# A change to a kernel

A Trainium2 kernel in raw Bass. Each change is traced through the code before it is run; then its result is given, and at the end why.

## The inputs

From the reference program:

~~~python
D_MODEL = 1024
BATCH = 1
SEQ = 256
DEPTH = 2
GRID_W = 64
CTX_LEN = 256
M_HEADS = 4
M_DQK = 128
M_DV = 256
M_CHUNK = 64
M_QK = M_HEADS * M_DQK
M_V = M_HEADS * M_DV
M_GATES = 2 * 2 * M_HEADS
A_HEADS = 8
A_KV_HEADS = 2
A_GROUP = A_HEADS // A_KV_HEADS
A_HD = 128
A_Q = A_HEADS * A_HD
A_KV = A_KV_HEADS * A_HD
Q_BLOCK = 128
ROPE_THETA = 10000.0
C_WIDTH = D_MODEL
CONV_K = 3
D_FF = 4 * D_MODEL
N_MOD = 6
EPS = 1e-6
COL_SIZES = (M_QK, M_QK, M_V, M_V, M_GATES, A_Q, A_KV, A_KV, C_WIDTH, C_WIDTH, C_WIDTH, D_MODEL, D_MODEL, D_MODEL)
IN_COLS = sum(COL_SIZES)
kernel_name = 'hybrid_mlstm_gqa_shortconv_prefix_block'
_drawn_inputs = setup_inputs
def setup_inputs(seed: int = 0) -> dict:
    key = jax.random.key(seed)
    ks = jax.random.split(key, 24)
    nrm = jax.random.normal
    f32 = jnp.float32
    ib = 0.1 * nrm(ks[8], (DEPTH, 2, 1, M_HEADS), f32)
    fb = 3.0 + jnp.linspace(0.0, 3.0, M_HEADS, dtype=f32)[None, None, None, :] + 0.1 * nrm(ks[9], (DEPTH, 2, 1, M_HEADS), f32)
    return {
        'x': nrm(ks[0], (BATCH, SEQ, D_MODEL), f32),
        'c': nrm(ks[1], (BATCH, D_MODEL), f32),
        'ctx': nrm(ks[2], (BATCH, CTX_LEN, D_MODEL), f32),
        'c_ctx': nrm(ks[3], (D_MODEL,), f32),
        'w_ada': nrm(ks[4], (DEPTH, D_MODEL, N_MOD * D_MODEL), f32) * (0.5 * D_MODEL ** -0.5),
        'b_ada': 0.02 * nrm(ks[5], (DEPTH, N_MOD * D_MODEL), f32),
        'norm1': 1.0 + 0.05 * nrm(ks[6], (DEPTH, D_MODEL), f32),
        'norm2': 1.0 + 0.05 * nrm(ks[7], (DEPTH, D_MODEL), f32),
        'w_in': nrm(ks[10], (DEPTH, D_MODEL, IN_COLS), f32) * D_MODEL ** -0.5,
        'mlstm_gate_b': jnp.concatenate([ib, fb], axis=2),
        'mlstm_norm': 1.0 + 0.05 * nrm(ks[11], (DEPTH, M_V), f32),
        'q_norm': 1.0 + 0.05 * nrm(ks[12], (DEPTH, A_HD), f32),
        'k_norm': 1.0 + 0.05 * nrm(ks[13], (DEPTH, A_HD), f32),
        'conv_w': nrm(ks[14], (DEPTH, CONV_K, C_WIDTH), f32) * CONV_K ** -0.5,
        'w_proj_m': nrm(ks[15], (DEPTH, M_V, D_MODEL), f32) * M_V ** -0.5,
        'w_proj_a': nrm(ks[16], (DEPTH, A_Q, D_MODEL), f32) * A_Q ** -0.5,
        'w_proj_c': nrm(ks[17], (DEPTH, C_WIDTH, D_MODEL), f32) * C_WIDTH ** -0.5,
        'w_out': nrm(ks[18], (DEPTH, D_MODEL, D_MODEL), f32) * D_MODEL ** -0.5,
        'w_up': nrm(ks[19], (DEPTH, D_MODEL, D_FF), f32) * D_MODEL ** -0.5,
        'w_down': nrm(ks[20], (DEPTH, D_FF, D_MODEL), f32) * D_FF ** -0.5,
        'final_norm': 1.0 + 0.05 * nrm(ks[21], (D_MODEL,), f32),
    }
def setup_inputs(seed=0):
    import zlib
    import numpy as np
    out = dict(_drawn_inputs(seed))
    spreads = {}
    factors = {'mlstm_norm': 8.0, 'q_norm': 8.0, 'k_norm': 8.0}
    for name, (base, spread) in spreads.items():
        noise = np.random.default_rng([zlib.crc32(name.encode()), seed]).standard_normal(out[name].shape)
        drawn = base * np.exp(spread * noise) if base else spread * noise
        out[name] = __import__('jax').numpy.asarray(drawn.astype(out[name].dtype))
    for name, factor in factors.items():
        out[name] = (out[name] * factor).astype(out[name].dtype)
    return out
~~~

## The kernel

This version passes the check below. Parts that the changes do not touch are left out, as marked.

~~~python
from contextlib import ExitStack
import numpy as np
import concourse.bass as bass
from concourse import mybir
F32 = mybir.dt.float32
F32R = mybir.dt.float32r
ALU = mybir.AluOpType
ACT = mybir.ActivationFunctionType
AX = mybir.AxisListType.X
P = 128
D = 1024
KT = D // P
DEPTH = 2
CTX = 256
LAT = 256
TOK = CTX + LAT
TT = TOK // P
GRID_W = 64
MH, MQK, MV = 4, 128, 256
AH, AKV, AHD = 8, 2, 128
CONV_K = 3
FF = 4 * D
PC = 256
NB = PC // P
NC = D // PC
# ... lines 26 to 32 stand in the diff
WARM = 2
KEEP = 2
SIZES = dict(mq=512, mk=512, mv=1024, mo=1024, mg=16, aq=1024, ak=256, av=256, cu=D, cb=D, cc=D, g0=D, g1=D, g2=D)
# ... lines 36 to 77 left out
C_AT = 2 * (NC - 1)
# ... lines 79 to 99 left out
    at, res = 0, []
# ... lines 101 to 113 left out
    for l, m, kind, v in ((0, 2, "sum", 2), (0, 3, "sum", 2), (0, 4, "sum", 2), (0, 5, "pe", 2), (1, 0, "sum", 2),
                          (1, 1, "sum", 2), (1, 2, "sum", 1), (1, 3, "sum", 1), (1, 4, "pe", 2), (1, 5, "pe", 2)):
        groups.append(dict(kind=kind, v=v, pieces=[(l, m, c) for c in range(NC)]))
# ... lines 117 to 134 left out
def make_plan():
# ... lines 136 to 141 left out
    def panel(kind, l, c, b=0, k="panel"):
# ... lines 143 to 146 left out
    def step(k, l, **kw):
        plan.append(dict(k=k, l=l, **kw))
    def later(at, k, l=0, **kw):
# ... lines 150 to 156 left out
        for wait, k in ((1, "adarow"), (2, "adaturn"), (2, "modulation")):
# ... lines 158 to 169 left out
        for i, at in enumerate(sums):
# ... lines 171 to 175 left out
        panel(kind, l, c, b, k="part")
        plan[-1]["kts"] = (a, e)
    def head(kind, l, c, b=0):
# ... lines 179 to 187 left out
    for l in range(DEPTH):
        more = l < DEPTH - 1
# ... lines 190 to 289 left out
        for i in range(AH + 2):
# ... lines 291 to 294 left out
            if i == 1 and not more:
                part(kind, l, c, b, 0, KH)
                step("qss", l, j=4)
            panel(kind, l, c, b)
            if i >= 2:
# ... lines 300 to 310 stand in the diff
            for n in range(FIRST_PAIRS):
                at = count["panel"] + 4 * n
# ... lines 313 to 378 left out
    for st in plan:
# ... lines 380 to 383 left out
    for i, st in enumerate(plan):
# ... lines 385 to 397 left out
    for st in plan:
# ... lines 399 to 407 left out
        elif k in ("apply", "normed"):
# ... lines 409 to 483 left out
        elif k in ("scores", "probs"):
# ... lines 485 to 489 left out
PLAN, NPANELS = make_plan()
PANELS = [st for st in PLAN if st["k"] == "panel"]
def panel_no(kind, l, c, b=0):
    return next(st["p"] for st in PANELS if (st["kind"], st["l"], st["c"], st["b"]) == (kind, l, c, b))
def trunk(nc, x, c, ctx_in, c_ctx, w_ada, b_ada, norm1, norm2, w_in, gate_b, mnorm, qnorm, knorm, conv_w,
          w_pm, w_pa, w_pc, w_out, w_up, w_down, fnorm, consts, out):
    ctx = ExitStack()
    with ctx:
        place = {}
        base = (nc.sbuf_base + 63) // 64 * 64
        def at(name, shape, dt, offset):
            return nc.alloc_sbuf_tensor_at(name, shape, dt, offset=base + offset)
# ... lines 502 to 520 left out
        G = o
        merged = at("merged", [P, KT, TOK], F32, o); o += K16
        panel_bytes = KT * PC * 4
        T = G + K16
# ... lines 525 to 535 left out
        sig_o = at("sig_o", [P, 2, NB, TOK], F32, T + 26688)
        y_tmp = at("y_tmp", [P, NB, TOK], F32, T + 34944)
        junk = at("junk", [P, MV], F32, T + 39040)
        g_col = at("g_col", [P, 4, TT, 8], F32, T + 40320)
        mstat = at("mstat", [P, TT, 6], F32, T + 40832)
        mss = at("mss", [P, TT], F32, T + 40960)
        mrs = at("mrs", [P, TT], F32, T + 41024)
# ... lines 543 to 554 stand in the diff
        n_sq = at("n_sq", [P, 2, 2, TOK], F32, T)
        n_sum = at("n_sum", [P, TOK], F32, T + 8192)
        n_t = at("n_t", [P, 2, TOK], F32, T + 10240)
        n_h = at("n_h", [P, 4, TOK], F32, T + 14336)
        f_out = at("f_out", [P, 2, D], F32, T + 22528)
        x_nat = at("x_nat", [P, 2, D], F32, G)
        g_nat = at("g_nat", [P, D], F32, G + 8192)
        fn_nat = at("fn_nat", [P, D], F32, G + 12288)
# ... lines 563 to 569 stand in the diff
        mean_h, eps = (small[:, i:i + 1] for i in range(1, 3))
        mean_at = [small[:, 35 - tt:39 - tt] for tt in range(TT)]
# ... lines 572 to 574 left out
        q_sd, q_rs = small[:, 16:24], small[:, 24:32]
        pars = [at(f"pars{i}", [P, P if i < 2 else 16], F32, o + 512 * i) for i in range(3)]; o += 1120
# ... lines 577 to 583 stand in the diff
        c2 = c_wide[:, :, C_AT:C_AT + 2]
        c2e = at("c2e", [P, KT, 2], F32, o); o += 64
# ... lines 586 to 595 left out
        pp = ctx.enter_context(nc.psum_tensor("pp", [P, 2, NB, TOK], F32))
        pc = ctx.enter_context(nc.psum_tensor("pc", [P, 4, TOK], F32))
        def sem(name):
            return ctx.enter_context(nc.semaphore(name))
# ... lines 600 to 611 left out
        s_raw = [sem(f"raw_loaded{i}") for i in range(RAW)]
# ... lines 613 to 615 left out
        panel_done = sem("panel_done")
        slot_free = [sem(f"slot_free{i}") for i in range(2)]
        full = [sem(f"bank_full{i}") for i in range(4)]
# ... lines 619 to 681 left out
        aqk_in = sem("aqk_copied")
        qsq_ready = sem("q_squares_ready")
# ... lines 684 to 689 stand in the diff
        pT_ready = sem("pT_ready")
        ya_ready = sem("ya_ready")
# ... lines 692 to 707 left out
        def cols(l):
            return slice(0, TOK) if l < DEPTH - 1 else slice(CTX, TOK)
# ... lines 710 to 717 left out
        def panel_source(st):
            kind, l, c, b = st["kind"], st["l"], st["c"], st["b"]
            if halved(st):
                ch, kh = divmod(c, 2)
                w, at_ = (w_down[l][b * D:(b + 1) * D, :], 0) if kind == "down" else (w_in[l], COL["mv"])
                return w[kh * (D // 2):(kh + 1) * (D // 2), :].rearrange("(k p) n -> p k n", p=P)[
                    :, :, at_ + ch * (D // 2):at_ + (ch + 1) * (D // 2)]
            if kind in COL:
                w, at_ = w_in[l], COL[kind]
            elif kind == "gate":
                w, at_ = w_in[l], COL[f"g{b}"]
            elif kind == "proj":
                w, at_ = (w_pm, w_pa, w_pc)[b][l], 0
            elif kind == "wo":
                w, at_ = w_out[l], 0
            elif kind == "up":
                w, at_ = w_up[l], b * D
            else:
                w, at_ = w_down[l][b * D:(b + 1) * D, :], 0
# ... lines 737 to 742 left out
        def ada_finished(eng, a):
            if ADA[a]["last"]:
                b, n = ada_bank[a]
                eng.wait_ge(full[b], n + 1)
            else:
                eng.wait_ge(ada_done, sum(not ADA[q]["last"] for q in range(a + 1)))
        qk_order = [st["j"] for st in PLAN if st["k"] == "qrot" and st["l"] == 0]
# ... lines 750 to 753 left out
        for st in PLAN:
# ... lines 755 to 785 left out
        def operand(st):
# ... lines 787 to 790 left out
            if kind == "wo":
# ... lines 792 to 794 left out
            n = 2 if kind == "up" else 1
            return hH, hL, h_ready, lambda kt: h_no[l, n] + kt + 1
# ... lines 797 to 802 stand in the diff
            b, n = u
            eng.wait_ge(full[b], n + 1)
            return pc[:, b, :]
        dchain = sem("vector_chain")
        def norm_cols(st):
            only_latent = st["l"] == DEPTH or (st["l"] == DEPTH - 1 and st["n"] == 2)
            return slice(CTX, TOK) if only_latent else slice(0, TOK)
        block = ctx.enter_context(nc.Block())
        @block.sync
        def _(sp):
            def load_ada(a):
# ... lines 814 to 817 left out
                if a >= FILL_N2[0]:
# ... lines 819 to 822 left out
                    elif home[0] == "Y":
                        sp.wait_ge(panel_done, panel_no("proj", l, NC - 1, 2) + 1)
                    else:
                        sp.wait_ge(panel_done, panel_no("up", 0, NC - 1, FF // D - 1) + 1)
                at_ = (q["m"] * NC + q["c"]) * PC
                sp.dma_start(ada_w[home][:, :, :], w_ada[q["l"]].rearrange("(k p) n -> p k n", p=P)[:, :, at_:at_ + PC]
                             ).then_inc(s_ada[home], 16)
            def load_pair(n):
# ... lines 831 to 839 left out
                at_ = (q["m"] * NC + 2 * q["j"]) * PC
                sp.dma_start(pair_w[q["home"]][:, :, :], w_ada[q["l"]].rearrange("(k p) n -> p k n", p=P)[:, :, at_:at_ + 2 * PC]
                             ).then_inc(s_pair[q["home"]], 16)
            def load_panel(p):
# ... lines 844 to 849 left out
                sp.dma_start(wide(to) if halved(PANELS[p]) else to, panel_source(PANELS[p])).then_inc(s_raw[p % RAW], 16)
# ... lines 851 to 862 left out
            for st in PLAN:
# ... lines 864 to 874 left out
                if st["k"] == "gate_nat":
                    sp.wait_ge(h_ready, h_no[DEPTH - 1, "m", NC - 1] + 1)
                    sp.dma_start(g_nat[:, :], b_ada[DEPTH - 1, 5 * D:6 * D].partition_broadcast(P)).then_inc(s_nat, 16)
# ... lines 878 to 885 left out
                if p >= 2:
                    if p >= RAW:
                        sp.wait_ge(panel_done, p - RAW + 1)
# ... lines 889 to 896 left out
        def _(pe):
# ... lines 898 to 902 left out
            def filled(ins, u):
                ins.then_inc(full[u[0]], 1)
            high_of = {h_ready: hH_ready, y_ready: yH_ready}
            def run_sums(st):
# ... lines 907 to 927 left out
                if not end:
                    last.then_inc(panel_done, 1)
            def run_heads(two):
# ... lines 931 to 933 left out
                hi, lo, ready, need = operand(two[0])
# ... lines 935 to 945 left out
            def run_values(st):
# ... lines 947 to 949 left out
                for tt in range(TT):
                    slot = (p - kh + tt // 2) % 2
                    if kh == 0 and tt % 2 == 0:
                        pe.wait_ge(slot_free[slot], (p + tt // 2) // 2)
                    dst, ts_ = pp[:, slot, tt % 2, :], slice(tt * P, (tt + 1) * P)
# ... lines 955 to 964 left out
                last.then_inc(panel_done, 1)
            def run_panel(st, kts=slice(0, KT)):
                p, kind, l = st["p"], st["kind"], st["l"]
                slot = p % 2
# ... lines 969 to 974 left out
                if p >= 2 and kts.start == 0:
                    pe.wait_ge(slot_free[slot], p // 2)
# ... lines 977 to 983 left out
                hi, lo, ready, need = operand(st)
                if kind == "av":
# ... lines 986 to 988 left out
                    for tt in range(TT):
                        dst = pp[:, slot, tt // 2, (tt % 2) * PC:(tt % 2 + 1) * PC]
# ... lines 991 to 1036 left out
            for st in PLAN:
# ... lines 1038 to 1093 left out
                elif k == "turn_nat":
                    half = st["half"]
                    pe.wait_ge(x_ready, x_no[l, "wo", 0, 2 * half + 1] + 1)
# ... lines 1097 to 1110 left out
                elif k == "ada":
# ... lines 1112 to 1117 left out
                    at_ = C_AT - 2 * i
# ... lines 1119 to 1245 left out
                elif k == "qrot":
# ... lines 1247 to 1252 left out
                    for b_ in range(NB):
                        src = k_a[:, b_, CTX:TOK] if j == 0 else q_a[:, 2 * (j - 1) + b_, CTX:TOK]
                        last = pe.matmul(b[:, b_ * LAT:(b_ + 1) * LAT], rot, src, start=True, stop=True)
                    filled(last, u[0])
# ... lines 1257 to 1274 stand in the diff
                    pe.wait_ge(p_ready, l * AH + h + 1)
                    for i in range(2):
# ... lines 1277 to 1282 left out
                    if 2 in u:
                        b = claim(u[2])
                        for kt in range(2):
                            for qt in range(2):
                                last = pe.transpose(b[:, kt * 256 + qt * P:kt * 256 + (qt + 1) * P],
                                                    pr[:, 2 * TOK + qt * CTX + kt * P:2 * TOK + qt * CTX + (kt + 1) * P],
                                                    ident)
                        filled(last, u[2])
                elif k == "attend":
                    h = st["h"]
                    kv = h // (AH // AKV)
                    pe.wait_ge(pT_ready, l * AH + h + 1)
# ... lines 1295 to 1308 stand in the diff
                p = st["p"]
                if p:
                    raw_arrived(act, p)
                if p >= HIGH:
                    act.wait_ge(panel_done, p - HIGH + 1)
                for a in (0, KH):
# ... lines 1315 to 1320 stand in the diff
            n_norm = n_hf = 0
            for l in range(DEPTH):
# ... lines 1323 to 1328 left out
            for st in PLAN:
# ... lines 1330 to 1337 left out
                elif k == "first_rest":
                    act.wait_ge(s_tables, 16)
                    act.activation(one_row[:, :], con[:, CONST_COLS - 16:CONST_COLS - 8], ACT.Copy).then_inc(one_row_ready, 1)
# ... lines 1341 to 1348 left out
                elif k == "first_mean":
                    act.wait_ge(s_const, 4)
                    act.wait_ge(xsq_ready, TT)
# ... lines 1352 to 1358 stand in the diff
                    ts_ = slice(0, TOK) if kind in ("mk", "ak") else cols(l)
                    src = pp[:, slot, :, ts_]
                    if kind in ("mk", "mq"):
                        act.wait_ge(panel_done, p + 1)
                        w = 1 if kind == "mk" else 0
                        act.activation(qk[:, 2 * c_:2 * c_ + 2, w, ts_], src, ACT.Copy,
                                       scale=1.0 if w else float(MQK) ** -0.5).then_inc(mqk_ready, 1)
                        act.wait_ge(mqk_ready, 4 * l + (c_ + 1 if w else 3 + c_))
                        act.sem_inc(slot_free[slot], 1)
                    elif kind == "mo":
                        act.wait_ge(panel_done, p + 1)
                        act.activation(sig_o[:, c_ % 2, :, ts_], src, ACT.Tanh, scale=0.5).then_inc(so_exp, 1)
                        act.wait_ge(so_exp, l * MH + c_ + 1)
                        act.sem_inc(slot_free[slot], 1)
                    elif kind in ("ak", "aq"):
                        j = 0 if kind == "ak" else c_ + 1
                        n = l * 5 + j + 1
                        dst = k_a[:, :, ts_] if kind == "ak" else q_a[:, 2 * c_:2 * c_ + 2, ts_]
                        act.wait_ge(panel_done, p + 1)
                        g = ROW_QN if j else ROW_KN
                        if j:
                            bk, un = next(q for q in PLAN if q["k"] == "qss" and q["l"] == l and q["j"] == j - 1)["u"][0]
                            act.wait_ge(full[bk], un + 1)
                        act.activation(q_sq[:, :, ts_], src, ACT.Square).then_inc(qsq_ready, 1)
                        act.activation(dst, src, ACT.Copy, scale=pars[l][:, g:g + 1]).then_inc(aqk_in, 1)
                        act.wait_ge(qsq_ready, n)
                        act.wait_ge(aqk_in, n)
                        act.sem_inc(slot_free[slot], 1)
                    elif kind == "gate":
                        n = (l * 3 + b_) * NC + c_
                        act.wait_ge(panel_done, p + 1)
# ... lines 1390 to 1393 left out
                        act.sem_inc(slot_free[slot], 1)
                    elif kind == "cc":
                        act.wait_ge(panel_done, p + 1)
                        if c_:
                            act.wait_ge(cu_ready, l * NC + c_)
                        act.activation(c_sb[:, :, ts_], src, ACT.Copy).then_inc(cc_ready, 1)
                        act.wait_ge(cc_ready, l * NC + c_ + 1)
                        act.sem_inc(slot_free[slot], 1)
                    elif kind == "cu":
# ... lines 1403 to 1405 left out
                        sg = slice(0, 2) if l < DEPTH - 1 else slice(1, 2)
# ... lines 1407 to 1412 stand in the diff
                        act.wait_ge(panel_done, p + 1)
# ... lines 1414 to 1417 left out
                        act.sem_inc(slot_free[slot], 1)
                        y_high(no, y_tmp[:, :, ts_], slice(2 * c_, 2 * c_ + 2), ts_)
                elif k == "squares":
# ... lines 1421 to 1428 left out
                    elif j == 1 and n_norm:
                        act.wait_ge(full[mean_use[n_norm - 1][0]], mean_use[n_norm - 1][1] + 1)
                    elif j >= 2:
                        act.wait_ge(sq_used, 5 * n_norm + 2 * j - 3)
                    if j == NC - 1:
                        act.activation(n_sq[:, 1, 0, ts_], xT[:, KT - 2, ts_], ACT.Square).then_inc(sq_half, 1)
# ... lines 1435 to 1440 stand in the diff
                    t0 = norm_cols(st).start // P
# ... lines 1442 to 1444 left out
                    b = bank(act, u["ss"])
                    act.activation(n_sd[:, t0:TT], b[:, t0:TT], ACT.Sqrt, bias=eps).then_inc(sd_ready, 1)
# ... lines 1447 to 1495 left out
                elif k == "apply":
                    ts_ = slice(0, TOK) if not (l == DEPTH - 1 and st["n"] == 2) else cols(l)
                    j = st["j"]
                    if j == 0 and st["n"] == 2:
                        act.wait_ge(panel_done, panel_no("wo", l, NC - 1) + 1)
                    elif j == 0 and l:
                        act.wait_ge(panel_done, panel_no("up", l - 1, NC - 1, 3) + 1)
# ... lines 1503 to 1515 left out
                elif k == "gate_w":
                    act.wait_ge(s_wg, 80 * (l + 1))
                    act.wait_ge(wgz_ready, l + 1)
                    act.activation(wg[:, :, 0:16], w_gate[:, :, :], ACT.Copy).then_inc(wgH_ready, 1)
# ... lines 1520 to 1524 left out
                elif k == "gate_e":
# ... lines 1526 to 1528 left out
                    for i, n in enumerate(("M_run", "M_back")):
                        act.activation(M_parts[i][0:8, :], rows[n][0:8, :], ACT.Copy).then_inc(MH_ready, 1)
                    act.activation(four[64:72, :], four[64:72, :], ACT.Exp).then_inc(eexp_ready, 1)
                elif k == "weigh":
                    h = st["h"]
                    act.wait_ge(gc_ready, l + 1)
                    if h:
                        bk, un = list(next(q for q in PLAN if q["k"] == "value" and q["l"] == l and q["h"] == h - 1)["u"].values())[-1]
                        act.wait_ge(full[bk], un + 1)
# ... lines 1538 to 1545 left out
                elif k in ("value", "norm_h"):
# ... lines 1547 to 1555 left out
                    act.activation(mrs[:, min(tts):TT], mss[:, min(tts):TT], ACT.Sqrt, scale=1.0 / MV, bias=eps).then_inc(mrs_ready, 1)
# ... lines 1557 to 1568 left out
                elif k == "scores":
                    h = st["h"]
                    act.wait_ge(nb_ready, l * AH + h + 1)
                    for qt in range(2):
                        b = bank(act, u[qt])
                        act.activation(pr[:, qt * TOK:(qt + 1) * TOK], b[:, :], ACT.Exp, bias=anb[:, qt:qt + 1],
                                       scale=q_sc[:, h, qt:qt + 1], accum_out=asum[:, qt:qt + 1]).then_inc(p_exp, 1)
                    if 2 in u:
                        b = bank(act, u[2])
                        for qt in range(2):
# ... lines 1579 to 1584 stand in the diff
                    act.activation(q_a[:, h, cols(l)], b[:, cols(l)], ACT.Copy).then_inc(free[u[0][0]], 1)
                elif k == "ysplit":
                    j = st["j"]
                    no = y_no[l, "a", j]
                    bk, un = next(q for q in PLAN if q["k"] == "attend" and q["l"] == l and q["h"] == 2 * j + 1)["u"][0]
                    act.wait_ge(free[bk], un + 1)
                    act.wait_ge(panel_done, panel_no("proj", l, NC - 1, 0) + 1)
                    act.activation(yH[:, 2 * j:2 * j + 2, cols(l)], q_a[:, 2 * j:2 * j + 2, cols(l)],
                                   ACT.Copy).then_inc(yH_ready, 1)
                elif k == "msplit":
                    j = st["j"]
                    act.wait_ge(m_ready, (l * 3 + 2) * NC + j + 1)
# ... lines 1597 to 1602 stand in the diff
            for a, e in ((0, 1), (1, 2), (2, 34)):
                pool.memset(ones_wide[:, a:e], float(a == 1)).then_inc(ones_ready, 1)
# ... lines 1605 to 1610 left out
            def first_rest():
                ks = slice(0, 2)
                pool.wait_ge(wH_ready, 1)
                pool.tensor_tensor(wL[:, 0, ks, :], raw[:, 0, ks, :], wH[:, 0, ks, :].bitcast(F32),
                                   ALU.subtract).then_inc(wL0_ready, 1)
# ... lines 1616 to 1621 stand in the diff
                if k == "panel":
                    kind, c_, b_ = st["kind"], st["c"], st["b"]
                    ts_ = cols(l)
                    if kind == "proj":
# ... lines 1626 to 1632 left out
                    elif kind == "cc" and c_ == 0:
                        pool.wait_ge(y_ready, y_no[l, "a", 3] + 1)
                        pool.wait_ge(panel_done, panel_no("gate", l, 1, 1) + 1)
                        pool.memset(c_u[:, :, :, 0:1], 0.0).then_inc(cpad, 1)
                        pool.memset(c_u[:, :, :, LAT + 1:LAT + 2], 0.0).then_inc(cpad, 1)
                    elif kind == "cb":
                        y_rest(y_no[l, "c", c_], y_tmp[:, :, ts_], slice(2 * c_, 2 * c_ + 2), ts_)
                elif k == "apply":
                    ts_ = slice(0, TOK) if not (l == DEPTH - 1 and st["n"] == 2) else cols(l)
                    j = st["j"]
                    if st["n"] == 1 and j == 0:
                        if l:
                            pool.wait_ge(panel_done, panel_no("down", l - 1, NC - 1, FF // D - 1) + 1)
# ... lines 1646 to 1650 left out
                    for kt in (2 * j, 2 * j + 1):
# ... lines 1652 to 1657 left out
                        pool.tensor_tensor(hL[:, kt, ts_], n_h[:, kt % 4, ts_], hH[:, kt, ts_].bitcast(F32),
                                           ALU.subtract).then_inc(h_ready, 1)
# ... lines 1660 to 1666 left out
                elif k == "gate_w":
                    pool.wait_ge(wgH_ready, l + 1)
                    pool.tensor_tensor(wg[:, :, 32:48], w_gate[:, :, :], wg[:, :, 0:16].bitcast(F32),
                                       ALU.subtract).then_inc(wg_ready, 1)
# ... lines 1671 to 1681 left out
                                                              pattern=[[sign, P]], channel_multiplier=-sign)
                    last.then_inc(mask_ready, 1)
# ... lines 1684 to 1689 stand in the diff
                elif k == "msplit":
                    j = st["j"]
                    pool.wait_ge(hH_ready, h_no[l, "m", j] + 1)
                    pool.tensor_tensor(hL[:, 2 * j:2 * j + 2, cols(l)], merged[:, 2 * j:2 * j + 2, cols(l)],
                                       hH[:, 2 * j:2 * j + 2, cols(l)].bitcast(F32), ALU.subtract).then_inc(h_ready, 1)
        @block.vector
        def _(dve):
# ... lines 1697 to 1704 left out
            def freed(ins, u):
                ins.then_inc(free[u[0]], 1)
            def split(st):
                p = st["p"]
                for i in range(2):
                    ks = slice(i * KH if p or i else 2, (i + 1) * KH)
                    dve.wait_ge(wH_ready, 2 * p + i + 1)
                    dve.tensor_tensor(wL[:, p % RAW, ks, :], raw[:, p % RAW, ks, :], wH[:, p % HIGH, ks, :].bitcast(F32),
                                      ALU.subtract).then_inc(wL_ready, 1)
# ... lines 1714 to 1718 left out
            for st in PLAN:
# ... lines 1720 to 1743 left out
                elif k == "adarow":
                    b = bank(dve, u[0])
                    if st["g"] >= 2:
                        bk, un = turned_use[st["g"] - 2]
                        dve.wait_ge(full[bk], un + 1)
                    freed(dve.tensor_copy(ada_rows[:, st["g"] % 2, :], b[:, 0:PC]), u[0])
                elif k == "turn_params":
                    for i in range(DEPTH):
                        up = u[i]
                        freed(dve.tensor_copy(pars[i][:, 0:ROWS], bank(dve, up)[:, 0:ROWS]), up)
                    for i in range(DEPTH):
                        dve.wait_ge(free[u[i][0]], u[i][1] + 1)
                    for i in range(DEPTH):
                        v = pars[i][:, ROW_MN:ROW_MN + 8]
                        start_link(dve.tensor_scalar(v, v, 0.5, None, ALU.mult))
                    dve.wait_ge(dchain, count[0])
# ... lines 1760 to 1766 stand in the diff
                    ts_ = cols(l)
                    src = pp[:, slot, :, ts_]
                    if kind == "mv":
                        if c_ % 2:
                            ch = c_ // 2
                            for i in range(2):
                                if i == 0:
                                    dve.wait_ge(mv_half, 2 * l + ch + 1)
                                else:
                                    dve.wait_ge(panel_done, p + 1)
                                sl = (p - 1 + i) % 2
                                dve.tensor_copy(vaug[:, 2 * i:2 * i + 2, 2 * ch:2 * ch + 2, 0:MV],
                                                pp[:, sl, :, :].rearrange("p b (h n) -> p b h n", h=2)).then_inc(mv_ready, 1)
                                dve.wait_ge(mv_ready, MH * l + 2 * ch + i + 1)
# ... lines 1781 to 1787 stand in the diff
                        dve.wait_ge(panel_done, p + 1)
                        dst = merged[:, 2 * c_:2 * c_ + 2, ts_] if b_ == 0 else gs[:, :, ts_]
                        dve.wait_ge(gate_exp, (l * 3 + b_) * NC + c_ + 1)
                        dve.scalar_tensor_tensor(out=dst, in0=gs[:, :, ts_], scalar=1.0, in1=src,
                                                 op0=ALU.add, op1=ALU.mult).then_inc(mt_ready, 1)
                        dve.wait_ge(mt_ready, (l * 3 + b_) * NC + c_ + 1)
                        dve.sem_inc(slot_free[slot], 1)
                    elif kind == "cu":
                        dve.wait_ge(panel_done, p + 1)
# ... lines 1797 to 1810 left out
                        dve.sem_inc(slot_free[slot], 1)
# ... lines 1812 to 1819 left out
                    elif kind == "cb":
                        dve.wait_ge(panel_done, p + 1)
# ... lines 1822 to 1832 left out
                        dve.sem_inc(slot_free[slot], 1)
                    elif kind == "up":
# ... lines 1835 to 1837 left out
                        kts = slice(2 * c_, 2 * c_ + 2)
                        dve.wait_ge(yH_ready, no + 1)
                        dve.tensor_tensor(yL[:, kts, ts_], y_tmp[:, :, ts_], yH[:, kts, ts_].bitcast(F32),
                                          ALU.subtract).then_inc(y_ready, 1)
                    elif natural(st):
                        if b_ < FF // D - 1:
                            dve.sem_inc(slot_free[slot], 1)
                    elif kind in ("wo", "down"):
                        dve.wait_ge(panel_done, p + 1)
# ... lines 1847 to 1860 left out
                        i.then_inc(x_ready, 1)
                        dve.wait_ge(x_half, n_half)
# ... lines 1863 to 1868 stand in the diff
                    pieces = ADA_GROUPS[g]["pieces"]
                    n = min(len(pieces), NC) if g >= NC else 1
                    for i in range(0, len(pieces), n):
                        l_, m_, c_ = pieces[i]
                        k0 = KT * m_ + 2 * c_
                        dst = modT[:, l_, k0:k0 + 2 * n, :].rearrange("p (c i) v -> p c i v", i=NB)
# ... lines 1875 to 1885 left out
                elif k == "weighted":
# ... lines 1887 to 1890 left out
                    if a == 0:
                        if n and PAIRS[n - 1]["j"]:
                            bk, un = pair_bank[n - 1]
                            dve.wait_ge(full[bk], un + 1)
# ... lines 1895 to 1911 left out
                elif k == "squares" and st["j"] < NC - 1:
# ... lines 1913 to 1915 left out
                    if j == 0:
                        if n_norm:
                            dve.wait_ge(full[mean_use[n_norm - 1][0]], mean_use[n_norm - 1][1] + 1)
# ... lines 1919 to 1926 left out
                elif k == "mean":
# ... lines 1928 to 1930 left out
                    dve.reciprocal(n_rs[:, t0:TT], n_sd[:, t0:TT]).then_inc(nrs_ready, 1)
# ... lines 1932 to 1981 left out
                elif k == "gate_tok":
# ... lines 1983 to 1986 left out
                    dve.tensor_copy(g_both[64:128, 0:CTX], g_both[0:64, CTX - 1::-1]).then_inc(gr_ready, 1)
                    dve.tensor_copy(g_both[64:128, CTX:TOK], g_both[0:64, TOK - 1:CTX - 1:-1]).then_inc(gr_ready, 1)
# ... lines 1989 to 1997 left out
                elif k == "gate_scan":
# ... lines 1999 to 2006 left out
                    dve.scalar_tensor_tensor(out=four[0:8, :], in0=b[0:8, :], scalar=gb[0:8, 0:1], in1=R["F_run"],
                                             op0=ALU.add, op1=ALU.subtract).then_inc(cols_in, 1)
# ... lines 2009 to 2011 left out
                    dve.scalar_tensor_tensor(out=four[64:72, :], in0=R["F_run"], scalar=-1.0, in1=R["M_run"],
                                             op0=ALU.mult, op1=ALU.subtract).then_inc(erow_ready, 1)
# ... lines 2014 to 2016 left out
                    dve.tensor_copy(four[32:40, CTX:TOK], four[0:8, TOK - 1:CTX - 1:-1]).then_inc(cols_in, 1)
                    dve.wait_ge(dchain, count[0])
                    dve.sem_inc(dback_ready, 1)
                elif k == "gate_e2":
# ... lines 2021 to 2027 left out
                    dve.tensor_copy(four[96:104, 0:CTX], four[64:72, CTX - 1::-1]).then_inc(cols_in, 1)
                    dve.tensor_copy(four[96:104, CTX:TOK], four[64:72, TOK - 1:CTX - 1:-1]).then_inc(cols_in, 1)
# ... lines 2030 to 2109 left out
                elif k == "qrot":
                    j = st["j"]
                    dve.wait_ge(dchain, count[0])
                    if qk_order.index(j) == 0:
# ... lines 2114 to 2120 stand in the diff
                        if b_ < NB - 1:
                            start_link(i)
                        else:
                            freed(i, u[0])
                    for b_ in range(NB):
                        start_link(dve.tensor_tensor(dst[b_], dst[b_], ropeC, ALU.mult))
# ... lines 2127 to 2129 left out
                    dve.tensor_tensor(dst[1], dst[1], q_t[:, 1, :], ALU.add).then_inc(qk_ready, 1)
# ... lines 2131 to 2155 left out
                elif k == "probs":
                    h = st["h"]
# ... lines 2158 to 2164 stand in the diff
                elif k == "gate_nat":
                    dve.wait_ge(s_nat, 32)
                    for i in range(2):
                        b = bank(dve, u[i])
                        v = g_nat[:, i * (D // 2):(i + 1) * (D // 2)]
                        freed(dve.tensor_tensor(v, v, b[:, :], ALU.add), u[i])
# ... lines 2171 to 2228 left out
~~~

## The check

Each version is built for the chip and then run in the instruction-level simulator with its race detector on. The run must end, and the outputs must be finite and agree with the reference within bounds. A version can fail by a data race, a semaphore race, a deadlock, NaN or inf, wrong values, a read of memory that it has not written, or a refusal by the build. The simulator fills memory that was never written with NaN and refuses most reads of bytes that still belong to an earlier tile.

## Change 1, to the kernel above

~~~diff
--- before.py
+++ after.py
@@ -26,7 +26,7 @@
 EPS = 1e-6
 ROPE_THETA = 10000.0
 ADAS = DEPTH * 6 * NC
-RAW = 4
+RAW = 3
 AHEAD = 2
 HIGH = 3
 KH = KT // 2
@@ -300,11 +300,13 @@
                 step("attend", l, h=i - 2)
             if i == 0 or i == 1 and more:
                 step("qss", l, j=3 + i)
+            if i == 1 and more:
+                step("qrot", l, j=4)
             if 1 <= i <= AH:
                 step("probs", l, h=i - 1)
             if i < AH:
                 step("scores", l, h=i)
-            if i < 2:
+            if i == 0 or i == 1 and not more:
                 step("qrot", l, j=3 + i)
         step("ysplit", l, j=3)
         if l == 0:
@@ -543,12 +545,18 @@
         w_gate = at("w_gate", [P, KT, 16], F32, T + 41088)
         wg = at("wg", [P, KT, P], F32R, T + 26688)
         gb = at("gb", [40, 2], F32, T + 41600)
-        v_a = at("v_a", [P, TT, PC], F32, T)
+        vH = at("vH", [P, TT, PC], F32R, T)
+        vL = at("vL", [P, TT, PC], F32R, T + 45184)
         k_a = at("k_a", [P, NB, TOK], F32, T + 4096)
+        kL = at("kL", [P, NB, TOK], F32R, T + 4096)
         q_a = at("q_a", [P, AH, TOK], F32, T + 8192)
+        qL = at("qL", [P, AH, TOK], F32R, T + 8192)
+        qH = at("qH", [P, TOK], F32R, T + 36864)
         pr = at("pr", [P, 6 * 256], F32, T + 24576)
-        prT = at("prT", [P, 6 * 256], F32, T + 30720)
-        q_t = at("q_t", [P, NB, LAT], F32, T + 36864)
+        prH = at("prH", [P, 6 * 256], F32R, T + 30720)
+        prL = at("prL", [P, 6 * 256], F32R, T + 39040)
+        q_sq = at("q_sq", [P, NB, TOK], F32, T + 39040)
+        q_turned = [at(f"q_turned{i}", [P, NB, LAT], F32, a) for i, a in enumerate((T + 30720, T + 36864))]
         c_sb = at("c_sb", [P, NB, TOK], F32, T)
         c_u = at("c_u", [P, NB, 2, LAT + 2], F32, T + 4096)
         c_acc = at("c_acc", [P, NB, 2, LAT], F32, T + 8256)
@@ -563,7 +571,7 @@
         f_t = at("f_t", [P, D // 2], F32, T)
         f_sq = at("f_sq", [P, D // 2], F32, T + 4096)
         par_rows = [at(f"par_rows{i}", [P, P], F32, T + 30720 + 512 * i) for i in range(3)]
-        o = T + 41664
+        o = T + 49856
         gs = at("gs", [P, NB, TOK], F32, o); o += NB * TOK * 4
         con = at("con", [P, CONST_COLS], F32, o); o += (CONST_COLS * 4 + 31) // 32 * 32
         small = at("small", [P, 40], F32, o); o += 160
@@ -577,7 +585,7 @@
         A = o
         ada_rows = at("ada_rows", [P, 2, PC], F32, o); o += NB * TOK * 4
         modT = at("modT", [P, 2, 48, 2], F32, o); o += 768
-        q_sq = at("q_sq", [P, NB, TOK], F32, A)
+        kH = at("kH", [P, NB, TOK], F32R, A)
         q_sc = at("q_sc", [P, AH, TT], F32, o); o += AH * TT * 4
         one_row = at("one_row", [P, 8], F32R, o); o += 32
         c_wide = at("c_wide", [P, KT, C_WIDE], F32, o); o += KT * C_WIDE * 4
@@ -684,6 +692,12 @@
         kn_ready = sem("k_normed")
         qk_ready = sem("qk_roped")
         av_ready = sem("av_ready")
+        vH_ready = sem("vH_ready")
+        kH_ready = sem("kH_ready")
+        kL_ready = sem("kL_ready")
+        qH_ready = sem("qH_ready")
+        qL_ready = sem("qL_ready")
+        prH_ready = sem("prH_ready")
         nb_ready = sem("neg_max_ready")
         p_exp = sem("p_exp_ready")
         p_ready = sem("p_scaled")
@@ -797,6 +811,14 @@
         def next_panel(st):
             p = st["p"] + AHEAD
             return PANELS[p] if p < NPANELS else None
+        def split_late(st):
+            return st["l"] == DEPTH - 1 and (st["kind"] == "wo" or (st["kind"], st["c"], st["b"]) == ("proj", NC - 1, 2))
+        def act_later(st):
+            return split_late(st) and st["c"] == NC - 1
+        def q_high(l, h, a, e):
+            return qH[:, a:e] if l == 0 else qL[:, h, a - CTX:e - CTX]
+        def probs_count(l, h):
+            return 3 * AH * l + (3 if l == 0 else 2) * h
         def raw_arrived(eng, p):
             eng.wait_ge(s_raw[p % RAW], 16 * (p // RAW + 1))
         def bank(eng, u, what=None):
@@ -1257,18 +1279,21 @@
                 elif k == "scores":
                     h = st["h"]
                     kv = h // (AH // AKV)
-                    pe.wait_ge(qk_ready, l * 5 + qk_order.index(h // 2 + 1) + 1)
                     if h == 0:
-                        pe.wait_ge(qk_ready, l * 5 + qk_order.index(0) + 1)
+                        pe.wait_ge(kL_ready, l + 1)
+                    pe.wait_ge(qL_ready, l * AH + h + 1)
+                    def score(dst, a, ks):
+                        hi, lo = q_high(l, h, a, a + P), qL[:, h, a:a + P]
+                        pe.matmul(dst, hi, kH[:, kv, ks], start=True, stop=False)
+                        pe.matmul(dst, hi, kL[:, kv, ks], start=False, stop=False)
+                        return pe.matmul(dst, lo, kH[:, kv, ks], start=False, stop=True)
                     for i in range(2):
                         b = claim(u[i])
-                        filled(pe.matmul(b[:, :], q_a[:, h, CTX + i * P:CTX + (i + 1) * P], k_a[:, kv, :],
-                                         start=True, stop=True), u[i])
+                        filled(score(b[:, :], CTX + i * P, slice(0, TOK)), u[i])
                     if 2 in u:
                         b = claim(u[2])
                         for i in range(2):
-                            last = pe.matmul(b[:, i * CTX:(i + 1) * CTX], q_a[:, h, i * P:(i + 1) * P], k_a[:, kv, 0:CTX],
-                                             start=True, stop=True)
+                            last = score(b[:, i * CTX:(i + 1) * CTX], i * P, slice(0, CTX))
                         filled(last, u[2])
                 elif k == "probs":
                     h = st["h"]
@@ -1295,14 +1320,16 @@
                     if h == 0:
                         pe.wait_ge(av_ready, l + 1)
                     b = claim(u[0])
+                    def weighted(dst, at_, kts):
+                        for kt in range(kts):
+                            vs, ps = slice(kv * P, (kv + 1) * P), slice(at_ + kt * 256, at_ + (kt + 1) * 256)
+                            pe.matmul(dst, vH[:, kt, vs], prH[:, ps], start=kt == 0, stop=False)
+                            pe.matmul(dst, vH[:, kt, vs], prL[:, ps], start=False, stop=False)
+                            last = pe.matmul(dst, vL[:, kt, vs], prH[:, ps], start=False, stop=kt == kts - 1)
+                        return last
                     if l < DEPTH - 1:
-                        for kt in range(2):
-                            pe.matmul(b[:, 0:CTX], v_a[:, kt, kv * P:(kv + 1) * P],
-                                      prT[:, 2 * TOK + kt * 256:2 * TOK + (kt + 1) * 256], start=kt == 0, stop=kt == 1)
-                    for kt in range(4):
-                        last = pe.matmul(b[:, CTX:TOK], v_a[:, kt, kv * P:(kv + 1) * P], prT[:, kt * 256:(kt + 1) * 256],
-                                         start=kt == 0, stop=kt == 3)
-                    filled(last, u[0])
+                        weighted(b[:, 0:CTX], 2 * TOK, 2)
+                    filled(weighted(b[:, CTX:TOK], 0, 4), u[0])
         @block.scalar
         def _(act):
             def split(st):
@@ -1315,6 +1342,9 @@
                     if p == 0:
                         act.wait_ge(s_raw[0] if a else s_first, 16)
                     act.activation(wH[:, p % HIGH, a:a + KH, :], raw[:, p % RAW, a:a + KH, :], ACT.Copy).then_inc(wH_ready, 1)
+            def round_query(l, h):
+                act.wait_ge(qk_ready, l * 5 + qk_order.index(h // 2 + 1) + 1)
+                act.activation(q_high(l, h, cols(l).start, TOK), q_a[:, h, cols(l)], ACT.Copy).then_inc(qH_ready, 1)
             def y_high(no, src, kts, ts_):
                 act.wait_ge(yf_ready, yf_of[no] + 1)
                 act.activation(yH[:, kts, ts_], src, ACT.Copy).then_inc(yH_ready, 1)
@@ -1352,7 +1382,7 @@
                     act.activation(n_sd[:, :], n_sd[:, :], ACT.Sqrt, scale=1.0 / D, bias=eps).then_inc(x_sd_ready, 1)
                 elif k == "panel":
                     nx = next_panel(st)
-                    if nx:
+                    if nx and not act_later(st):
                         split(nx)
                     kind, p, c_, b_ = st["kind"], st["p"], st["c"], st["b"]
                     slot = p % 2
@@ -1407,6 +1437,10 @@
                         for b in range(NB):
                             wt = pars[l][:, ROW_CONV + 2 * c_ + b:ROW_CONV + 2 * c_ + b + 1]
                             act.activation(c_acc[:, b, sg, :], c_u[:, b, sg, 0:LAT], ACT.Copy, scale=wt).then_inc(c1_ready, 1)
+                    elif kind == "av":
+                        act.wait_ge(panel_done, p + 1)
+                        act.activation(vH[:, :, :], pp[:, slot, :, :].rearrange("p b (t n) -> p (b t) n", t=2),
+                                       ACT.Copy).then_inc(vH_ready, 1)
                     elif kind == "cb":
                         y_high(y_no[l, "c", c_], y_tmp[:, :, ts_], slice(2 * c_, 2 * c_ + 2), ts_)
                     elif kind == "up":
@@ -1435,6 +1469,8 @@
                         act.wait_ge(x_ready, x_needed(st))
                         act.activation(n_sq[:, 1, 1, ts_], xT[:, KT - 1, ts_], ACT.Square).then_inc(sq_ready, 1)
                         act.activation(small[:, 13:14], eps, ACT.Sqrt)
+                        if l == DEPTH - 1 and st["n"] == 2:
+                            split(PANELS[panel_no("wo", l, NC - 1) + AHEAD])
                     else:
                         act.activation(n_sq[:, j % 2, :, ts_], xT[:, 2 * j:2 * j + 2, ts_], ACT.Square).then_inc(sq_ready, 1)
                 elif k == "mean":
@@ -1579,6 +1615,20 @@
                             act.activation(pr[:, 2 * TOK + qt * CTX:2 * TOK + (qt + 1) * CTX], b[:, qt * CTX:(qt + 1) * CTX],
                                            ACT.Exp, bias=anb[:, 2 + qt:3 + qt], scale=q_sc[:, h, 2 + qt:3 + qt],
                                            accum_out=asum[:, 2 + qt:3 + qt]).then_inc(p_exp, 1)
+                    if h < AH - 1:
+                        round_query(l, h + 1)
+                elif k == "qrot" and st["j"] == 2:
+                    act.wait_ge(qk_ready, l * 5 + 2)
+                    act.activation(kH[:, :, :], k_a[:, :, :], ACT.Copy).then_inc(kH_ready, 1)
+                    round_query(l, 0)
+                elif k == "probs":
+                    if l == 0 and st["h"] == 0:
+                        act.wait_ge(qk_ready, l * 5 + 5)
+                    elif st["h"]:
+                        attend = next(q for q in PLAN if q["k"] == "attend" and (q["l"], q["h"]) == (l, st["h"] - 1))["u"][0]
+                        act.wait_ge(full[attend[0]], attend[1] + 1)
+                    for i in range(3 if 2 in u else 2):
+                        act.activation(prH[:, i * TOK:(i + 1) * TOK], bank(act, u[i])[:, :], ACT.Copy).then_inc(prH_ready, 1)
                 elif k == "attend":
                     h = st["h"]
                     b = bank(act, u[0])
@@ -1597,6 +1647,8 @@
                     act.wait_ge(panel_done, panel_no("gate", l, NC - 1, 2) + 1)
                     act.activation(hH[:, 2 * j:2 * j + 2, cols(l)], merged[:, 2 * j:2 * j + 2, cols(l)],
                                    ACT.Copy).then_inc(hH_ready, 1)
+                    if l == DEPTH - 1 and j == NC - 1:
+                        split(PANELS[panel_no("proj", l, NC - 1, 2) + AHEAD])
         @block.gpsimd
         def _(pool):
             pool.memset(c_wide[:, :, :], 0.0).then_inc(c_zeroed, 1)
@@ -1616,6 +1668,10 @@
             def y_rest(no, src, kts, ts_):
                 pool.wait_ge(yH_ready, no + 1)
                 pool.tensor_tensor(yL[:, kts, ts_], src, yH[:, kts, ts_].bitcast(F32), ALU.subtract).then_inc(y_ready, 1)
+            def query_rest(l, h):
+                pool.wait_ge(qH_ready, l * AH + h + 1)
+                pool.tensor_tensor(qL[:, h, cols(l)], q_a[:, h, cols(l)], q_high(l, h, cols(l).start, TOK).bitcast(F32),
+                                   ALU.subtract).then_inc(qL_ready, 1)
             n_norm = n_hf = n_hc = 0
             for st in PLAN:
                 k, l, u = st["k"], st["l"], st["u"]
@@ -1684,6 +1740,12 @@
                 elif k == "turn":
                     h = st["h"]
                     y_rest(y_no[l, "m", h], y_tmp[:, :, cols(l)], slice(2 * h, 2 * h + 2), cols(l))
+                elif k == "qrot" and st["j"] == 2:
+                    pool.wait_ge(kH_ready, l + 1)
+                    pool.tensor_tensor(kL[:, :, :], k_a[:, :, :], kH[:, :, :].bitcast(F32), ALU.subtract).then_inc(kL_ready, 1)
+                    query_rest(l, 0)
+                elif k == "scores" and st["h"] < AH - 1:
+                    query_rest(l, st["h"] + 1)
                 elif k == "ysplit":
                     j = st["j"]
                     y_rest(y_no[l, "a", j], q_a[:, 2 * j:2 * j + 2, cols(l)], slice(2 * j, 2 * j + 2), cols(l))
@@ -1760,7 +1822,7 @@
                     dve.sem_inc(s_par, 1)
                 elif k == "panel":
                     nx = next_panel(st)
-                    if nx:
+                    if nx and not split_late(st):
                         split(nx)
                     kind, p, c_, b_ = st["kind"], st["p"], st["c"], st["b"]
                     slot = p % 2
@@ -1781,7 +1843,9 @@
                                 dve.sem_inc(slot_free[sl], 1)
                     elif kind == "av":
                         dve.wait_ge(panel_done, p + 1)
-                        dve.tensor_copy(v_a[:, :, :], pp[:, slot, :, :].rearrange("p b (t n) -> p (b t) n", t=2)).then_inc(av_ready, 1)
+                        dve.wait_ge(vH_ready, l + 1)
+                        dve.tensor_tensor(vL[:, :, :], pp[:, slot, :, :].rearrange("p b (t n) -> p (b t) n", t=2),
+                                          vH[:, :, :].bitcast(F32), ALU.subtract).then_inc(av_ready, 1)
                         dve.wait_ge(av_ready, l + 1)
                         dve.sem_inc(slot_free[slot], 1)
                     elif kind == "proj":
@@ -1863,6 +1927,8 @@
                         dve.wait_ge(dchain, count[0])
                         dve.wait_ge(x_ready, n + 1)
                         dve.sem_inc(slot_free[slot], 1)
+                    if nx and split_late(st):
+                        split(nx)
                 elif k == "modulation":
                     g = st["g"]
                     b = bank(dve, u[0])[:, PC:PC + 16].rearrange("p (i c v) -> p c i v", i=NB, v=2)
@@ -2114,7 +2180,7 @@
                         dve.wait_ge(y_ready, y_no[l, "m", MH - 1] + 1)
                     if l * 5 + qk_order.index(j):
                         dve.wait_ge(qk_ready, l * 5 + qk_order.index(j))
-                    b = bank(dve, u[0])
+                    b, q_t = bank(dve, u[0]), q_turned[l]
                     dst = [k_a[:, b_, CTX:TOK] if j == 0 else q_a[:, 2 * j - 2 + b_, CTX:TOK] for b_ in range(NB)]
                     for b_ in range(NB):
                         i = dve.tensor_tensor(q_t[:, b_, :], b[:, b_ * LAT:(b_ + 1) * LAT], ropeS, ALU.mult)
@@ -2158,7 +2224,9 @@
                     nb = 3 if 2 in u else 2
                     for i in range(nb):
                         b = bank(dve, u[i])
-                        freed(dve.tensor_copy(prT[:, i * TOK:(i + 1) * TOK], b[:, :]), u[i])
+                        dve.wait_ge(prH_ready, probs_count(l, h) + i + 1)
+                        ps = slice(i * TOK, (i + 1) * TOK)
+                        freed(dve.tensor_tensor(prL[:, ps], b[:, :], prH[:, ps].bitcast(F32), ALU.subtract), u[i])
                     for i in range(nb):
                         dve.wait_ge(free[u[i][0]], u[i][1] + 1)
                     dve.sem_inc(pT_ready, 1)
~~~

### Trace

1. The hunks, in order.
 - `RAW` 4→3: raw panel slots and `s_raw` semaphores.
 - Plan: for `more` (l=0), `qrot` j=4 moves ahead of `probs` at i=1.
 - Buffers: `v_a` becomes `vH`/`vL`; new `kL`, `qL` over `k_a`, `q_a`; `qH`, `prH`, `prL`, `q_turned`; `q_sq` moves to T+39040; `kH` takes `A`; the base after T grows 41664→49856.
 - Six semaphores and the helpers `split_late`, `act_later`, `q_high`, `probs_count`.
 - PE: scores and attend become three-term F32R products.
 - ACT: `round_query`, `vH`, `kH`, `prH` copies and delayed splits.
 - Pool: `query_rest`, `kL`. DVE: `vL`, `prL`, delayed split, `q_t` per layer.

2. Space. T grows by 8192 bytes. One raw slot is KT*PC*4 = 8192 bytes, and `RAW` drops by one. If raw is sized by `RAW`, as `raw[:, p % RAW, ...]` indicates, the net is zero. `vL` spans T+45184 to T+49280, below 49856. `prL` spans 39040 to 45184, just touching `vL`. `kH` is 4096 bytes at `A`, the size reserved there by `o += NB * TOK * 4`.

3. Layout. `vH` T..4096 (TT*PC*4 = 4096), `k_a` 4096..8192, `q_a` 8192..24576, `pr` 24576..30720, `prH` 30720..36864, `qH` 36864..38912. `q_turned[0]` 30720..32768 lies in `prH`; `q_turned[1]` 36864..38912 lies in `qH`. At l=1, `q_high` returns `qL[:, h, a-CTX:e-CTX]`, so columns 0..255 of `qL` hold the high part and columns CTX..TOK the low part; `qH` is unused there.

4. Does `qL` overwrite `q_a` while it is still read? For l=1, ACT writes columns 0:256, which a latent-only layer does not use in `q_a`. Pool then computes `q_a[:,h,256:512] - qL[:,h,0:256]` in place after `qH_ready` l*AH+h+1. For l=0 Pool subtracts `qH` in place over all columns. Pool waits for ACT's read through `qH_ready`, and PE waits `qL_ready`. Element-for-element overlap is safe. Later, attend's ACT copy writes `q_a[:, h, cols(l)]` after the `full` of attend, which follows scores h on PE through `pT_ready`. That order holds.

5. Does `round_query(l, h+1)` overwrite `qH` at l=0 while PE scores h read it? It runs after the `bank(act, u[...])` waits of scores h, including `2 in u`, so all three score groups of h are full. `filled` of the last matmul covers the earlier ones. It closes.

6. `q_turned[0]` versus `prH` at l=0: qrot j=4 now precedes probs 0, and ACT waits `qk_ready >= 5` before the first `prH` write. That is after the final add reading `q_t`. At l=1 `q_turned[1]` overlaps `qH`, whose last reader is scores of layer 0, long before layer-1 qrot; layer 1 does not use `qH`. Could `q_sq` or `g_col` at T+40320 be in the way? `prL` at T+39040..45184 overlaps `junk`, `g_col`, `mstat`, `w_gate`, `gb`; `q_sq` overlaps 39040..43136. Are the mLSTM uses of those finished when `q_sq` is written by `ak`/`aq`?

7. The `q_sq` write is by ACT: `act.wait_ge(panel_done, p + 1)`, then `activation(q_sq[:, :, ts_], src, ACT.Square)`. Old `q_sq` at `A` aliased `ada_rows`; new aliases `junk` (T+39040..40064), `y_tmp`'s end (34944+4096 = 39040, touching only), `g_col`, `mss`, `mrs`, `w_gate`, `gb`. `g_col`'s readers are ACT, DVE and perhaps PE in the weigh/value stage of the last head. `w_gate` readers are the gate stage. `junk` and `mss` are written by ACT in value/norm_h, in ACT order but with a pipeline. The `ak`/`aq` panels for attention come when? The first `qrot` in the plan makes DVE wait `dve.wait_ge(y_ready, y_no[l, "m", MH - 1] + 1)`. The `aq` panel branch itself writes `k_a` and `q_a` at T+4096..24576 through ACT, which also overlie mLSTM buffers, so the order between the heads and these panels is needed there as well.

8. For j>0 there is `full` of qss j-1 before `q_sq`. For j=0 only `panel_done` stands in the printed lines. `ACT` in program order has passed norm_h of the last head before `ak`, if the plan puts it so; `mrs` is read by DVE and DVE produces what the last `y_tmp` holds, with ACT's `y_high` waiting `yf_ready`. ACT's `y_high` for the last head (waiting `yf_ready`) would imply DVE finished `mrs`, `g_col` and `gb` uses. The first DVE qrot wait on `y_ready` for "m" concerns Pool's `y_tmp` read of 34944..39040, which meets `q_turned[1]`; that is retained. The ordering of `turn` and `ak` in the plan is left out.

9. `gate_w` at l=1 loads `w_gate` by DMA at T+41088, which now aliases `prL`/`q_sq` of layer 0. The printed lines show `act.wait_ge(s_wg, 80 * (l + 1))` but the load lies in omitted sync lines. `sig_o` T+26688..34880 and `wg` alias `pr`, so any layer-1 gate load of `w_gate` had only to wait for whatever used T+41088 before: `n_*`, `c_*`, `f_*` tiles end below T+30720. Previously no attention tile reached it. The guard of the layer-1 load must now be after the last layer-0 attend. Is it? The neighbouring loads use waits of late panel kind, and `wg` itself is under `prT`-era memory, but the DMA line cannot be read. `gb` likewise. This stays open.

10. `kH` at `A` aliases `ada_rows`, which DVE copies at `adarow` steps. Previously `q_sq` lived there, written in the `ak`/`aq` panels and last read by PE qss. `kH` lives from qrot j=2 through scores 7. Does any `adarow` occur in that interval? `adarow` steps come from ada groups with kind "pe": (0,5) and (1,4), (1,5), plus the early ones; and from groups with "sum", which also use `weighted`. `count["panel"] + 4 * n` in `if l == 0` schedules the pairs after the attention, following `ysplit`. Old `q_sq` lasted until qss j=4 at i=1, with `kH` now until i=7; the pair schedule begins after the loop, so no printed `adarow` intrudes. PE reads of `kH` end before attend 7. The first write of `kH` follows `qk_ready >= l*5+2`; earlier `ada_rows` use is past. It closes on printed lines.

11. qrot order: "j==2" ACT waits `qk_ready >= l*5+2`, requiring that `qk_order` begin with {0, 1}, with `kH` reading `k_a`. The condition `qk_order.index(h//2+1)` handles queries. Does `qrot` j=2 follow j=0 and j=1 in the plan? With i=0 giving j=3 and i=1 giving j=4, j=0,1,2 precede. The ACT wait 2 does not include j=2, as h=0 needs only j=1. It closes. Moving qrot 4 earlier than probs 0 is uniform across engines, as all walk `PLAN`.

12. Could PE stall? At l=0, i=1, PE performs qss 4, qrot 4, probs 0, scores 1. ACT's probs 0 waits `qk_ready` 5, given by DVE qrot 4, which needs its q in `q_a` and PE's qrot bank; neither needs probs 0. Bank rotation among four `pc` banks: probs 0 transposes claim banks freed by earlier steps in order. No cycle appears.

13. `prH` WAR: ACT waits `full` of attend h-1 before rewriting. DVE's `prL` write follows `prH_ready`, hence that wait. Counts: `probs_count(0,h)=3h`, `probs_count(1,h)=24+2h`; layer 0 emits 24 in total. Both ACT and DVE read one bank, but DVE waits for ACT's `prH_ready`, so no bank conflict. The bank is freed only by DVE, after ACT. `av`: DVE waits `vH_ready`, and `slot_free` follows `av_ready`. `vH`'s write after `panel_done` at T+0 takes the slot of DVE's former `v_a` write; ACT's waits must now cover the earlier uses of those bytes.

14. Splits. With `RAW`=3, slot p is reloaded after `panel_done >= p-RAW+1`; raw p-3 must also have been read by the splitters. PE panel p-3 needs both parts, so done implies read. Loads at p>=2 wait by `RAW`: p+2 needs raw of p-1 done. For `wo`, `split_late` on DVE runs after x_ready; act skips c=NC-1 and splits in squares j=NC-1 or msplit j=NC-1. At proj (c=3,b=2) `act_later` holds and msplit does PANELS[p+2]; for wo c=3 the squares branch does so. Could PE need panel p+1's weights earlier? Panel p+1's split was issued at panel p-1. PE's next need, p+2, comes after msplit. For wo c=0..2 DVE splits after x work; ACT splits first. Order of `wH_ready` counts is kept: msplit j=3 precedes wo 0 in the plan, whose split is p+3. For wo 3, squares j=3 n=2 precedes `up` 0. No cycle: msplit waits panel_done of gate and `m_ready`, both earlier. The proj `split_late` on DVE stands after `if nx and split_late(st)`, which is general to the panel step.

15. Operands: F32R pairs, PE reads of F32R written by ACT and Pool as F32R; `kH`,`qL` slices are 4-byte in SBUF; Pool touches no PSUM. Accumulation groups of `attend` in one bank run sequentially, each starting afresh on disjoint columns, so a clear harms nothing.

16. Weighing: the new waits cover the visible reuse. The riskiest new access is `prL`/`q_sq` over `w_gate`, `g_col` and `junk`, whose layer-1 guard lies in omitted lines; for the head buffers the line nearest to closing it is `act.wait_ge(yf_ready, yf_of[no] + 1)` in `y_high`. If it failed, a race would be met first. No printed line shows a fault, so the forecast is a pass, with a race the chief alternative.

Verdict before the run: it passes the check (chance of passing: 66 in 100).

### Result

The version passed the check. It also gave the right result on a Trainium2 chip.

## Why change 1 passed

A near version failed with a data race:

~~~text
RaceCondition: Single-core race (core 0)
WRITE(prH_106) without proper synchronization with prior op WRITE(q_turned0_109) which is DVE instruction #342, but this WRITE is only synchronized with DVE instructions through #336.
Prior Instruction I-16561 : DVE TensorTensor wait:S[bank_full3]>=27 out=[dt.float32@q_turned0_109_set:[[512, 128], [1, 256]]] in=[dt.float32@pc_set+1536:[[2048, 128], [1, 256]], dt.float32@con_128_set+520:[[832, 128], [1, 256]]] op=AluOpType.mult  update:S[vector_chain]++1
[cut]
~~~

From that version to this one:

~~~diff
--- before.py
+++ after.py
@@ -1623,4 +1623,9 @@
                     round_query(l, 0)
                 elif k == "probs":
+                    if l == 0 and st["h"] == 0:
+                        act.wait_ge(qk_ready, l * 5 + 5)
+                    elif st["h"]:
+                        attend = next(q for q in PLAN if q["k"] == "attend" and (q["l"], q["h"]) == (l, st["h"] - 1))["u"][0]
+                        act.wait_ge(full[attend[0]], attend[1] + 1)
                     for i in range(3 if 2 in u else 2):
                         act.activation(prH[:, i * TOK:(i + 1) * TOK], bank(act, u[i])[:, :], ACT.Copy).then_inc(prH_ready, 1)
~~~

The tightest place is the shared memory of `prH` and `q_turned[0]`, both starting at T+30720. `q_turned[0]` takes NB*LAT*4 = 2048 bytes, so it lies under the start of `prH`. DVE writes and reads `q_t` there in layer 0's qrot steps, and ACT writes `prH` at probs.

Walking `PLAN` in the same order does not order the two engines. Nor, here, does waiting for the full `pc` bank of probs 0: PE had not waited for DVE's work of the last rotation when it gave that signal.

The guard is `act.wait_ge(qk_ready, l * 5 + 5)` before the first `prH` copy. The fifth `qk_ready` comes from the last rotation's final add, `dst[1], dst[1], q_t[:, 1, :]`. Moving `qrot` j=4 ahead of `probs` lets that add come without needing probs 0.

The near version lacks both waits in this branch. Its message names WRITE(`prH_106`) against WRITE(`q_turned0_109`) by DVE #342, with synchronization only through #336. The input `pc_set+1536` and the multiply fit `q_t[:, 0, :]` from bank 3, likely of j=4.

The rule comes from the message: the write needs synchronization with the earlier DVE write. At layer 1 `q_turned[1]` lies under `qH`, outside `prH`. The other removed wait, on `full[attend[0]]`, repeats one that ACT has already made: the plan puts `attend` h-1 before `probs` h, and ACT's `attend` step waits for the same bank in `b = bank(act, u[0])`. Its loss alone was not run.

The trace in hindsight. Step 6 decided it: it found the overlap in `prH` and quoted the wait for `qk_ready` 5; step 13 added the attend wait.

Step 16 ranked "`prL`/`q_sq` over `w_gate`" as riskiest; the near run, with two waits taken out, broke at `prH` over `q_turned0`, which neither confirms nor refutes that ranking. Step 15's "written by ACT and Pool" is incomplete: DVE writes `vL` and `prL`. Step 10's "closes on printed lines" is false: the lines that place `adarow` are partly left out.

Steps 7 to 9 left the `ak` order and layer-1 gate load open, and step 11's place for qrot 0 to 2 rested on left-out lines. The pass shows no fault there in the simulated run, without showing which line guards each place.

To carry over. When a new buffer written by one engine is laid over another engine's scratch, find a wait that covers the last scratch access before the first new write; a full-bank wait on a third engine need not cover it.
